# A change to a kernel

A Trainium2 kernel in raw Bass. Each change is traced through the code before it is run; then its result is given, and at the end why.

## The inputs

From the reference program:

~~~python
D_MODEL = 1024
BATCH = 1
SEQ = 1024
DEPTH = 2
EPS = 1e-6
D_MIX = D_MODEL
SSD_HEADS = 8
SSD_HEAD_DIM = 64
SSD_INNER = SSD_HEADS * SSD_HEAD_DIM
SSD_GROUPS = 2
SSD_HPG = SSD_HEADS // SSD_GROUPS
SSD_STATE = 128
SSD_CONV = 4
SSD_CHUNK = 128
SSD_XBC = SSD_INNER + 2 * SSD_GROUPS * SSD_STATE
DT_MIN = 0.001
DT_MAX = 0.1
MLA_HEADS = 4
MLA_NOPE = 64
MLA_ROPE = 32
MLA_V = 64
MLA_Q_RANK = 256
MLA_KV_RANK = 128
ROPE_THETA = 10000.0
MAX_POS_OFFSET = 1024
SWA_HEADS = 4
SWA_KV_HEADS = 2
SWA_HEAD_DIM = 64
WINDOW = 128
ATTN_BLOCK = 128
SSD_IN = SSD_INNER + SSD_XBC + SSD_HEADS
MLA_IN = MLA_Q_RANK + MLA_KV_RANK + MLA_ROPE
SWA_IN = (SWA_HEADS + 2 * SWA_KV_HEADS) * SWA_HEAD_DIM
D_IN = SSD_IN + MLA_IN + SWA_IN
D_FF = 2816
FFN_CONV = 3
kernel_name = "hybrid_ssd_mla_swa_convffn_adaln"
~~~

The reference program's inputs, by name, type and shape:

~~~text
x: float32 [1, 1024, 1024]
c: float32 [1, 1024]
positions: int32 [1, 1024]
ada_w: float32 [2, 1024, 6144]
ada_b: float32 [2, 6144]
norm1_g: float32 [2, 1024]
norm2_g: float32 [2, 1024]
w_in: float32 [2, 1024, 2472]
ssd_conv_w: float32 [2, 4, 1024]
ssd_conv_b: float32 [2, 1024]
ssd_dt_bias: float32 [2, 8]
ssd_a_log: float32 [2, 8]
ssd_d: float32 [2, 8]
ssd_norm_g: float32 [2, 512]
mla_q_norm_g: float32 [2, 256]
mla_w_uq: float32 [2, 256, 384]
mla_kv_norm_g: float32 [2, 128]
mla_w_ukv: float32 [2, 128, 512]
swa_sinks: float32 [2, 4]
w_out: float32 [2, 1024, 1024]
ffn_w_up: float32 [2, 1024, 5632]
ffn_conv_w: float32 [2, 3, 5632]
ffn_conv_b: float32 [2, 5632]
ffn_w_down: float32 [2, 2816, 1024]
final_norm_g: float32 [1024]
~~~

## The kernel

This version passes the check below. Parts that the changes do not touch are left out, as marked.

~~~python
from contextlib import ExitStack
import numpy as np
import concourse.bass as bass
from concourse import mybir
F32 = mybir.dt.float32
F32R = mybir.dt.float32r
I32 = mybir.dt.int32
ALU = mybir.AluOpType
ACT = mybir.ActivationFunctionType
AX = mybir.AxisListType
P = 128
T = 1024
D = 1024
KT = D // P
DEPTH = 2
EPS = 1e-6
HALF = 512
BLK = 128
NB = T // BLK
SSD_HEADS, SSD_INNER, SSD_XBC = 8, 512, 1024
MLA_H, MLA_NOPE, MLA_ROPE, MLA_V = 4, 64, 32, 64
MLA_QR, MLA_KVR = 256, 128
# ... lines 23 to 34 left out
MLA_SCALE = float((MLA_NOPE + MLA_ROPE) ** -0.5)
# ... lines 36 to 49 stand in the diff
     [(0, COL_DT, 8), (64, COL_KR, 32), (96, COL_KR + 16, 16), (112, COL_KR, 16)]]
# ... lines 51 to 53 left out
T_MISC, T_XBC, T_Z = 4, 8, 16
# ... lines 55 to 58 left out
R_N1, R_N2, R_ADAB, R_CW, R_CB, R_SN, R_QN, R_KN, R_END = 0, 8, 16, 64, 96, 104, 108, 110, 111
FR = 88
def build(nc, x, c, positions, ada_w, ada_b, norm1_g, norm2_g, w_in, ssd_conv_w, ssd_conv_b,
# ... lines 62 to 64 left out
    K = 1024
    base = 16512
    at = {"x": base, "h": base + 32 * K, "hl": base + 96 * K, "raw": base + 112 * K,
          "e": base + 120 * K, "f": base + 184 * K}
    def place(name, shape, dt, offset):
        return nc.alloc_sbuf_tensor_at(name, shape, dt, offset=offset)
# ... lines 71 to 77 left out
    xT = place("xT", [P, KT, T], F32, at["x"])
    hHi = place("hHi", [P, KT, T], F32R, at["h"])
    hLo = place("hLo", [P, KT, T], F32R, at["h"] + 32 * K)
    raw = [place(f"raw{s}", [P, 1024], F32, at["raw"] + 4 * K * s) for s in range(2)]
    wHi = [place(f"wHi{s}", [P, 1024], F32R, at["hl"] + 8 * K * s) for s in range(2)]
    wLo = [place(f"wLo{s}", [P, 1024], F32R, at["hl"] + 8 * K * s + 4 * K) for s in range(2)]
    nt = [place(f"nt{i}", [P, T], F32, at["f"] + 4 * K * i) for i in range(4)]
    cs = place("cs", [P, T], F32, at["f"] + 16 * K)
    E = [at["e"] + 4 * K * i for i in range(16)]
# ... lines 87 to 89 left out
    sv = place("swaV", [P, T], F32, E[3])
    misc = place("misc", [P, T], F32, E[4])
    cq = place("cq", [P, 2, T], F32, E[5])
    ckv = place("ckv", [P, T], F32, E[7])
    xbc = place("xbc", [P, 8, T], F32, E[8])
    zs = place("zs", [P, 4, T], F32, X4)
    sHi = place("swaHi", [P, 2, T], F32R, E[4])
    sLo = place("swaLo", [P, 2, T], F32R, E[6])
    mHi = place("mlaHi", [P, 2, T], F32R, E[0])
# ... lines 99 to 113 stand in the diff
    pt = [place(f"probT{i}", [P, T], F32, at["hl"] + 8 * K + 4 * K * i) for i in range(2)]
    xd = place("xdt", [P, NB, 8, 64], F32, R[0])
    xe = place("xdtEnd", [P, NB, 8, 64], F32, R[4])
    bt = [place(f"Btok{g}", [P, NB, P], F32, R[8 + g]) for g in range(2)]
    Mt = [place(f"Mt{i}", [P, 4, P], F32, R[10] + 2 * K * i) for i in range(2)]
# ... lines 119 to 124 stand in the diff
    dte = place("dte", [P, NB, 8], F32, R[14] + 1280 + 512)
    gHi = [[place(f"gHi{q}{k}", [P, T], F32R, E[4 * q + 2 * k]) for k in range(2)] for q in range(2)]
# ... lines 127 to 129 left out
    ident = small("ident", [P, P])
    band = small("band", [P, 2, P])
    caus01 = small("caus01", [P, P])
    prm = small("prm", [P, R_END + 1])
    ffp = small("ffp", [P, 2 * FR])
    mod = small("mod", [P, ADA_TILES])
    scl = small("scl", [P, 2, KT])
    cact = small("cact", [P, KT])
# ... lines 138 to 142 left out
    rst = small("rst", [P, 16])
    fng = small("fng", [P, KT])
    bank = [nc.alloc_psum_tensor(f"bank{i}", [P, 1024], F32) for i in range(4)]
    def half(pair, i):
        return bank[pair][:, HALF * i:HALF * (i + 1)]
    xtail = nc.dram_tensor("xtail", [P, 4, T], F32, kind="Internal").ap()
# ... lines 149 to 165 left out
    with ExitStack() as st:
# ... lines 167 to 169 left out
        with nc.Block() as block:
# ... lines 171 to 230 left out
            def _(dve):
# ... lines 232 to 255 left out
                for i in range(2 * KT):
                    g, k = divmod(i, KT)
                    if k == 0:
                        ins = dve.tensor_scalar(adas[g][:], adaw[i][:], cact[:, 0:1], None, ALU.mult)
                    else:
                        dve.wait_ge(s["ada_done"], i)
                        ins = dve.scalar_tensor_tensor(out=adas[g][:], in0=adaw[i][:], scalar=cact[:, k:k + 1], in1=adas[g][:],
                                                       op0=ALU.mult, op1=ALU.add)
                    ins.then_inc(s["ada_done"], 1)
# ... lines 265 to 271 stand in the diff
        misc_clear dt_abs dt_exp dt_sum dt_ln dt_ready
        mn_sq mn_sum mn_rstd mn_dve mp_full mp_q mp_kv rope_dve
# ... lines 274 to 280 stand in the diff
        def of_layer(w):
            return w[bass.ds(layer, 1)]
        w_in_l, ada_l, out_l = of_layer(w_in), of_layer(ada_w), of_layer(w_out)
# ... lines 284 to 290 left out
        def run_mlp(eng, up, finish, down):
# ... lines 292 to 309 left out
            finish(NG - 1, 0)
# ... lines 311 to 317 stand in the diff
            if u >= 4 * MLA_H:
# ... lines 319 to 337 left out
        with nc.Block() as block:
            @block.sync
            def _(sp):
# ... lines 341 to 355 left out
                def load_pack(n, kind, m):
# ... lines 357 to 359 left out
                    sem = s[f"raw_loaded{n % 2}"]
                    dst = raw[n % 2][:].rearrange("p (k m) -> p k m", k=KT)
                    if kind == "win":
                        w = w_in_l.rearrange("o (k p) m -> p (o k) m", p=P)
                        for a, b, width in WIN_COLS[m]:
                            sp.dma_start(dst[:, :, a:a + width], w[:, :, b:b + width]).then_inc(sem, 16)
                    else:
                        w = out_l.rearrange("o (k p) m -> p (o k) m", p=P)
# ... lines 368 to 374 stand in the diff
                        else:
# ... lines 376 to 393 stand in the diff
                        sp.wait_ge(s["sd_y"], NB)
                        sp.dma_start(xT[:, 4:8, :], xtail).then_inc(s["tail_loaded"], 16)
# ... lines 396 to 418 left out
                    eng.tensor_tensor(wLo[slot][:], raw[slot][:], fview(wHi[slot][:]), ALU.subtract).then_inc(s["split_lo"], 1)
# ... lines 420 to 442 left out
            @block.tensor
# ... lines 444 to 458 stand in the diff
                pe.transpose(bank[3][:, 0:R_END], nt[3][0:R_END, 0:P], ident[0:R_END, 0:R_END])
# ... lines 460 to 465 left out
                def norm_sum(i):
# ... lines 467 to 471 left out
                    for b in range(NB):
# ... lines 473 to 537 stand in the diff
                    for h in range(SWA_H):
                        r = slice(64 * (h // 2), 64 * (h // 2) + 64)
                        o = bank[i % 2][:, h * 256 + (0 if i else BLK):(h + 1) * 256]
                        last = mm(o, sq[r, h % 2, i * BLK:(i + 1) * BLK], sk[r, lo:(i + 1) * BLK], start=True, stop=True)
# ... lines 542 to 547 stand in the diff
                    for h in range(SWA_H):
# ... lines 549 to 551 left out
                    last.then_inc(s["sw_t"], 1)
# ... lines 553 to 562 stand in the diff
                                      svt[:, i - 1 + b, (h // 2) * 64:(h // 2) * 64 + 64], start=b == (0 if i else 1), stop=b == 1)
# ... lines 564 to 607 left out
                def ml_out(u):
                    i, h = divmod(u, MLA_H)
# ... lines 610 to 617 stand in the diff
                    last.then_inc(s["ml_o"], 1)
# ... lines 619 to 628 left out
                        to_features(u // 4 - 1, "ml_x", "ml_lo", "ml_y")
# ... lines 630 to 636 stand in the diff
                pe.wait_ge(s["sd_c"], 1)
                pe.wait_ge(s["ml_lo"], NB)
                mm(half(3, 1)[:, 0:64], ident[:, P - 1:P].to_broadcast([P, P]), adt[:, :, 0:8], start=True, stop=True).then_inc(s["sd_t"], 1)
# ... lines 640 to 649 left out
                for g in range(2):
                    pe.wait_ge(s["sd_xd"], 3 + g)
# ... lines 652 to 657 stand in the diff
# ... lines 658 to 666 left out
# ... lines 667 to 675 stand in the diff
                def sd_back(v):
                    ch, g = divmod(v, 2)
                    if g == 0:
                        pe.wait_ge(s["sd_h"], 1 + 2 * ch)
# ... lines 680 to 691 left out
                for v in range(2 * NB):
# ... lines 693 to 730 stand in the diff
                        j, col = m // 4, (m % 4) * P
                        if m % 4 == 0:
                            pe.wait_ge(s["split_lo"], down_pack(G) + j + 1)
# ... lines 734 to 753 left out
# ... lines 754 to 768 stand in the diff
                            pool.wait_ge(s["ada_prod"], r - j)
                            pool.wait_ge(s["ada_used"], r)
                            pool.tensor_tensor(acc, acc, w, ALU.add).then_inc(s["ada_used"], 1)
# ... lines 772 to 785 left out
# ... lines 786 to 793 stand in the diff
                        act.wait_ge(s["x_updated"], k + 1)
# ... lines 795 to 813 left out
                def silu_of(j):
                    act.wait_ge(s[f"pair_free{j % 2}"], (T_XBC + j) // 2 + 1)
                    A(xbc[:, j, :], xbc[:, j, :], ACT.Silu).then_inc(s["xbc_act"], 1)
                for n in range(N_WIN):
# ... lines 818 to 823 stand in the diff
                        dst = ([sq[:, 0, :], sq[:, 1, :], sk[:], sv[:], misc[:], cq[:, 0, :], cq[:, 1, :], ckv[:]])[m]
# ... lines 825 to 830 stand in the diff
                            A(hp[:, 1:2], hp[:, 1:2], ACT.Exp).then_inc(s["dt_exp"], 1)
                            act.wait_ge(s["dt_sum"], 1)
                            A(nt[3][0:8, :], nt[2][0:8, :], ACT.Ln).then_inc(s["dt_ln"], 1)
# ... lines 834 to 839 left out
                    else:
                        if m == T_Z:
# ... lines 842 to 864 stand in the diff
# ... lines 865 to 897 left out
                for u in range(4 * NB):
# ... lines 899 to 901 left out
# ... lines 902 to 907 stand in the diff
                A(aend[:], half(3, 1)[:, 0:64].rearrange("p (b r) -> p b r", b=NB), ACT.Copy).then_inc(s["sd_c"], 1)
                act.wait_ge(s["sd_c"], 2)
                A(dec[:], aend[:], ACT.Exp).then_inc(s["sd_c"], 1)
# ... lines 911 to 915 left out
                for v in range(2 * NB):
                    ch, g = divmod(v, 2)
# ... lines 918 to 924 left out
# ... lines 925 to 937 stand in the diff
# ... lines 938 to 965 left out
            def _(dve):
# ... lines 967 to 998 left out
                dve.tensor_tensor(mod[:, 0:ADA_FIRST], mod[:, 0:ADA_FIRST], prm[:, R_ADAB:R_ADAB + ADA_FIRST], ALU.add).then_inc(s["mod_first"], 1)
# ... lines 1000 to 1003 left out
                def dt_work():
# ... lines 1005 to 1024 left out
                    for b in range(NB):
# ... lines 1026 to 1033 stand in the diff
                    for d in (1, 2, 3):
                        if d > 1:
                            dve.wait_ge(s["conv_tap"], 2 * j + d - 1)
                        col = R_CW + (3 - d) * 8 + j
# ... lines 1038 to 1062 stand in the diff
                    dve.tensor_tensor(qh[h][a, :], ps[a, :], cs[a, :], ALU.mult).then_inc(s["mp_q"], 1)
                    dve.wait_ge(s["mp_q"], 3 * h + 2)
                    dve.tensor_tensor(qh[h][a, :], qh[h][a, :], rt[a, :], ALU.add).then_inc(s["mp_q"], 1)
# ... lines 1066 to 1135 left out
                for u in range(4 * NB):
# ... lines 1137 to 1140 left out
                        ml_norm(u // 4 - 1)
# ... lines 1142 to 1151 stand in the diff
                dve.wait_ge(s["sd_c"], 2)
                dve.tensor_tensor(dte[:], aend[:], adt[:, :, 0:8], ALU.subtract).then_inc(s["sd_xe0"], 1)
                dve.memset(hst[0][:], 0.0).then_inc(s["sd_h"], 1)
# ... lines 1155 to 1176 left out
                    dve.tensor_tensor(Mt[v % 2][:], Mt[v % 2][:], cbm[v % 2][:].unsqueeze(1).to_broadcast([P, 4, P]), ALU.mult).then_inc(s["sd_M"], 1)
# ... lines 1178 to 1182 left out
                    dve.tensor_tensor(new[:], old[:], dec[:, ch, :].unsqueeze(2).to_broadcast([P, 8, 64]), ALU.mult).then_inc(s["sd_h"], 1)
                    dve.wait_ge(s["sd_h"], 2 + 2 * ch)
                    dve.wait_ge(s["sd_st"], 2 * ch + 2)
                    dve.tensor_tensor(new[:], new[:], half(ch % 2, 1).rearrange("p (h d) -> p h d", h=8), ALU.add).then_inc(s["sd_h"], 1)
# ... lines 1187 to 1193 left out
                    dve.tensor_tensor(xbc[:, 0:4, c0], xbc[:, 0:4, c0], zs[:, :, c0], ALU.mult).then_inc(s["sd_y"], 1)
                for v in range(2 * NB):
                    mix(v)
                    if v % 2:
                        if v // 2 < NB - 1:
                            next_state(v // 2)
# ... lines 1200 to 1215 stand in the diff
                    dve.wait_ge(s["pack_used"], N_OUT0 + m + 1)
                    if m == 4:
                        dve.wait_ge(s["tail_loaded"], 16)
# ... lines 1219 to 1290 left out
                    dve.tensor_tensor(nt[2][:], nt[2][:], nt[k % 2][:], ALU.add).then_inc(s["acc"], 1)
# ... lines 1292 to 1349 left out
~~~

## The check

Each version is built for the chip and then run in the instruction-level simulator with its race detector on. The run must end, and the outputs must be finite and agree with the reference within bounds. A version can fail by a data race, a semaphore race, a deadlock, NaN or inf, wrong values, a read of memory that it has not written, or a refusal by the build. The simulator fills memory that was never written with NaN and refuses most reads of bytes that still belong to an earlier tile.

## Change 1, to the kernel above

~~~diff
--- before.py
+++ after.py
@@ -36,14 +36,14 @@
 SWA_SCALE = float(SWA_D ** -0.5)
 NEG = -1.0e30
 N_WIN = 20
-ADA_SCAN = (2, 6, 12)
+ADA_AT = (1, 6, 7)
 PACKS = [("win", t) for t in range(N_WIN)] + [("out", m) for m in range(KT)]
 N_PRE = len(PACKS)
 N_OUT0 = N_PRE - KT
 WIN_AT = {PACKS[n][1]: n for n in range(N_PRE) if PACKS[n][0] == "win"}
 ADA_FIRST = 2 * KT
 ADA_TILES = 6 * KT
-ADA_PACKS = ADA_TILES
+ADA_PACKS = 4 * KT
 WIN_COLS = (
     [[(0, COL_SQ, 64), (64, COL_SQ + 128, 64)], [(0, COL_SQ + 64, 64), (64, COL_SQ + 192, 64)],
      [(0, COL_SK, 128)], [(0, COL_SV, 128)],
@@ -99,15 +99,15 @@
     mLo = place("mlaLo", [P, 2, T], F32R, E[2])
     yHi = place("ssdHi", [P, 4, T], F32R, E[12])
     yLo = place("ssdLo", [P, 4, T], F32R, E[8])
-    adaAcc = nt[0:2]
+    adaE = [place(f"adaE{k}", [P, D], F32, E[8 + k]) for k in range(KT)]
     R = [at["h"] + 4 * K * i for i in range(16)]
     qh = [place(f"mlaQ{h}", [P, T], F32, R[h]) for h in range(4)]
     kh = [place(f"mlaK{h}", [P, T], F32, R[4 + h]) for h in range(4)]
     vt = place("mlaV", [P, NB, 256], F32, R[8])
-    svt = place("swaVtok", [P, NB, P], F32, R[10])
+    svt = place("swaVtok", [P, NB, P], F32, E[3])
     rt = place("ropeTmp", [P, T], F32, R[11])
-    wuq = place("wuq", [P, 2, MLA_H, P], F32, R[12])
-    wukv = place("wukv", [P, MLA_H, P], F32, R[13])
+    wuq = place("wuq", [P, 2, MLA_H, P], F32, at["f"] + 12 * K)
+    wukv = place("wukv", [P, MLA_H, P], F32, at["f"] + 8 * K)
     otok = [place(f"otok{i}", [P, 256], F32, R[14] + K * i) for i in range(2)]
     stat = place("stat", [P, 3, 6, 4], F32, R[15])
     pr = [place(f"prob{i}", [P, T], F32, at["hl"] + 4 * K * i) for i in range(2)]
@@ -119,6 +119,7 @@
     Cs = [place(f"Cdec{i}", [P, 4, P], F32, R[11] + 2 * K * i) for i in range(2)]
     hst = [place(f"hstate{i}", [P, 8, 64], F32, R[12] + 2 * K * i) for i in range(2)]
     cbm = [place(f"cbm{i}", [P, P], F32, R[13] + 512 * i) for i in range(2)]
+    sqc = [place(f"sqc{i}", [P, 4, P], F32, R[15] + 2 * K * i) for i in range(2)]
     adt = place("adt", [P, NB, 40], F32, R[14])
     aend = place("aend", [P, NB, 8], F32, R[14] + 1280)
     dec = place("dec", [P, NB, 8], F32, R[14] + 1280 + 256)
@@ -265,7 +266,7 @@
                 dve.wait_ge(s["ada_sum"], 2)
                 dve.tensor_copy(mod[:, 0:ADA_FIRST], bank[2][:, 0:ADA_FIRST])
     names = """raw_loaded0 raw_loaded1 split_hi split_lo pack_used params_loaded uproj_loaded
-        tail_saved tail_loaded params_transposed params_copied mod_first mod_rest ada_loaded0 ada_loaded1 ada_part ada_used ada_prod dve_step act_step
+        tail_saved tail_loaded params_transposed params_copied mod_first mod_rest ada_loaded0 ada_loaded1 ada_early ada_early_loaded0 ada_early_loaded1 ada_part ada_used ada_prod dve_step act_step
         n1_sq n1_acc n1_sum n1_rstd n1_spread n1_scaled n1_hi n1_lo
         n2_sq n2_acc n2_sum n2_rstd n2_spread n2_scaled n2_hi n2_lo
         pair_free0 pair_free1 conv_base conv_tap xbc_act
@@ -274,7 +275,7 @@
         sw_vt sw_vcopied sw_s sw_m sw_n sw_e sw_t sw_ca sw_cd sw_o sw_x sw_y sw_hi sw_lo
         ml_s ml_n ml_e ml_t ml_ca ml_cd ml_o ml_x ml_y ml_hi ml_lo
         sd_xe sd_xe0 sd_t sd_c sd_xt sd_xd sd_bt sd_bc sd_cb sd_seg sd_dec sd_M sd_yd sd_eb sd_cs sd_st sd_y
-        sd_h sd_sq sd_ss sd_rstd sd_rd sd_hi sd_lo
+        sd_h sd_sq sd_ss sd_rstd sd_spread sd_rd sd_hi sd_lo
         x_updated down_full down_free0 down_free1 up_base up_tap up_silu up_mul up_hi up_lo""".split()
     with nc.Fori(0, DEPTH) as layer, ExitStack() as st:
         s = sems(st, names)
@@ -311,7 +312,7 @@
             down(NG - 2, 1, ("down", NG - 1))
             down(NG - 1, 0, None)
         def ada_at(j):
-            return half(3, 0)[:, 256 + KT * j:256 + KT * (j + 1)] if j < 3 else half(2, 0)[:, 256 + KT * (j - 3):256 + KT * (j - 2)]
+            return (half(3, 1) if j < 2 else half(3, 0))[:, 256 + KT * j:256 + KT * (j + 1)]
         def nothing(G, par):
             pass
         def copiers(u):
@@ -368,7 +369,7 @@
                         sp.dma_start(dst, w[:, :, m * P:(m + 1) * P]).then_inc(sem, 16)
                 def load_ada():
                     for r in range(ADA_PACKS):
-                        j, k = divmod(r, KT)
+                        j, k = 2 + r // KT, r % KT
                         if r < 2:
                             sp.wait_ge(s["split_hi"], N_WIN - 1 + r)
                             sp.wait_ge(s["split_lo"], N_WIN - 1 + r)
@@ -376,18 +377,27 @@
                             sp.wait_ge(s["ada_used"], r - 1)
                         w, col = (ada_l, (j + 2) * D) if j < 4 else (ada_next, (j - 4) * D)
                         sp.dma_start(raw[r % 2][:], w[:, k * P:(k + 1) * P, col:col + D].rearrange("o p m -> (o p) m")).then_inc(s[f"ada_loaded{r % 2}"], 16)
+                def load_early(j):
+                    for k in range(KT):
+                        if j:
+                            sp.wait_ge(s["ada_early"], k + 1)
+                        sp.dma_start(adaE[k][:], ada_l[:, k * P:(k + 1) * P, (j + 2) * D:(j + 3) * D].rearrange("o p m -> (o p) m")).then_inc(s[f"ada_early_loaded{j}"], 16)
                 for n, (kind, m) in enumerate(PACKS):
-                    if kind == "win" and m == T_XBC:
-                        sp.wait_ge(s["n1_lo"], KT)
-                        sp.dma_start(xtail, xT[:, 4:8, :]).then_inc(s["tail_saved"], 16)
-                    if n == N_OUT0:
-                        sp.wait_ge(s["pack_used"], N_OUT0)
+                    if kind == "win" and m in (2, 4):
+                        load_early(m // 2 - 1)
+                    if kind == "win" and m == N_WIN - 2:
+                        sp.wait_ge(s["dt_ready"], 1)
+                        sp.wait_ge(s["mn_sum"], 1)
                         for k in range(2):
                             wq = of_layer(mla_w_uq)[:, k * P:(k + 1) * P, :].rearrange("o p (h d) -> p (o h) d", h=MLA_H)
                             sp.dma_start(wuq[:, k, :, 0:96], wq).then_inc(s["uproj_loaded"], 16)
                             sp.dma_start(wuq[:, k, :, 96:112], wq[:, :, 80:96]).then_inc(s["uproj_loaded"], 16)
                             sp.dma_start(wuq[:, k, :, 112:128], wq[:, :, 64:80]).then_inc(s["uproj_loaded"], 16)
                         sp.dma_start(wukv[:], of_layer(mla_w_ukv).rearrange("o p (h d) -> p (o h) d", h=MLA_H)).then_inc(s["uproj_loaded"], 16)
+                    if kind == "win" and m == T_XBC:
+                        sp.wait_ge(s["n1_lo"], KT)
+                        sp.dma_start(xtail, xT[:, 4:8, :]).then_inc(s["tail_saved"], 16)
+                    if n == N_OUT0:
                         load_ada()
                         sp.wait_ge(s["ada_used"], ADA_PACKS)
                     if n == N_OUT0 + 2:
@@ -444,15 +454,31 @@
             def _(pe):
                 mm = pe.matmul
                 ones = caus01[:, P - 1:P]
-                def dense(pair, w_hi, w_lo, r_hi, r_lo, kts, k_ready=None):
+                def dense_step(pair, k, w_hi, w_lo, r_hi, r_lo, first, last_k):
+                    for q, (w, r) in enumerate(((w_hi, r_hi), (w_hi, r_lo), (w_lo, r_hi))):
+                        for hf in range(2):
+                            last = mm(half(pair, hf), w(k), r(k)[:, HALF * hf:HALF * (hf + 1)],
+                                      start=first and q == 0, stop=last_k and q == 2)
+                    return last
+                def dense(pair, w_hi, w_lo, r_hi, r_lo, kts):
                     for k in range(kts):
-                        if k_ready is not None:
-                            pe.wait_ge(s[k_ready], k + 1)
-                        for q, (w, r) in enumerate(((w_hi, r_hi), (w_hi, r_lo), (w_lo, r_hi))):
-                            for hf in range(2):
-                                last = mm(half(pair, hf), w(k), r(k)[:, HALF * hf:HALF * (hf + 1)],
-                                          start=k == 0 and q == 0, stop=k == kts - 1 and q == 2)
+                        last = dense_step(pair, k, w_hi, w_lo, r_hi, r_lo, k == 0, k == kts - 1)
                     return last
+                def dense_two(n0, r_hi, r_lo, ks, k_ready):
+                    for t, k in [(0, ks[0]), (0, ks[1])] + [(t, ks[i + 2 - 2 * t]) for i in range(KT - 2) for t in (0, 1)] + [(1, ks[-2]), (1, ks[-1])]:
+                        if t == 0 and k in k_ready:
+                            pe.wait_ge(s[k_ready[k][0]], k_ready[k][1])
+                        if k == ks[0]:
+                            pe.wait_ge(s["split_lo"], n0 + t + 1)
+                        last = dense_step(t, k, tile_of(t, wHi), tile_of(t, wLo), r_hi, r_lo, k == ks[0], k == ks[-1])
+                        if k == ks[-1]:
+                            last.then_inc(s["pack_used"], 1)
+                def tile_of(n, w):
+                    return lambda k: w[n % 2][:, k * P:(k + 1) * P]
+                def h_hi(k):
+                    return hHi[:, k, :]
+                def h_lo(k):
+                    return hLo[:, k, :]
                 def spread(out_, column):
                     return mm(out_, column.to_broadcast([P, P]), ident[:], start=True, stop=True)
                 pe.wait_ge(s["params_loaded"], 16 * 15)
@@ -473,65 +499,63 @@
                         last = spread(bank[2][:, b * P:(b + 1) * P], rst[:, b:b + 1])
                     last.then_inc(s[f"n{i}_spread"], 1)
                 def ada_sum(j):
-                    pe.wait_ge(s["ada_used"], KT * (j + 1))
+                    pe.wait_ge(s["ada_early" if j < 2 else "ada_used"], KT * (j % 2 + 1 if j < 2 else j - 1))
                     for m in range(KT):
-                        last = mm(ada_at(j)[:, m:m + 1], adaAcc[j % 2][:, m * P:(m + 1) * P],
+                        last = mm(ada_at(j)[:, m:m + 1], nt[(2 if j < 2 else 0) + j % 2][:, m * P:(m + 1) * P],
                                   caus01[:, P - 1:P], start=True, stop=True)
                     last.then_inc(s["ada_part"], 1)
-                def tile_of(n, w):
-                    return lambda k: w[n % 2][:, k * P:(k + 1) * P]
                 norm_sum(1)
-                for n, (kind, m) in enumerate(PACKS[:N_OUT0]):
-                    pe.wait_ge(s["split_lo"], n + 1)
-                    if m >= 2:
-                        pe.wait_ge(s[f"pair_free{m % 2}"], m // 2)
-                    dense(m % 2, tile_of(n, wHi), tile_of(n, wLo), lambda k: hHi[:, k, :], lambda k: hLo[:, k, :],
-                          KT, "n1_lo" if m == 0 else None).then_inc(s["pack_used"], 1)
+                dense_two(0, h_hi, h_lo, range(KT), {k: ("n1_lo", k + 1) for k in range(KT)})
+                for m in range(2, N_WIN):
+                    pe.wait_ge(s["split_lo"], m + 1)
+                    pe.wait_ge(s[f"pair_free{m % 2}"], m // 2)
+                    dense(m % 2, tile_of(m, wHi), tile_of(m, wLo), h_hi, h_lo, KT).then_inc(s["pack_used"], 1)
+                    if m == 4:
+                        pe.wait_ge(s["params_copied"], 4)
+                        ada_sum(0)
+                        ada_sum(1)
+                    if m == 13:
+                        pe.wait_ge(s["mn_sq"], 3)
+                        for b in range(NB):
+                            for k in range(2):
+                                mm(half(2, 0)[:, b:b + 1], nt[k][:, b * P:(b + 1) * P], ones, start=k == 0, stop=k == 1)
+                            last = mm(half(2, 0)[:, NB + b:NB + b + 1], nt[2][:, b * P:(b + 1) * P], ones, start=True, stop=True)
+                        last.then_inc(s["mn_sum"], 1)
+                    if m == 15:
+                        pe.wait_ge(s["mod_rest"], 1)
+                        pe.wait_ge(s["mn_rstd"], 3)
+                        for b in range(2 * NB):
+                            last = spread(bank[2 + b // NB][:, (b % NB) * P:(b % NB + 1) * P], rst[:, b:b + 1])
+                        last.then_inc(s["mn_sum"], 1)
+                    if m == 17:
+                        pe.wait_ge(s["mn_dve"], 3)
+                        for b in range(NB):
+                            last = pe.transpose(bank[3][:, b * P:(b + 1) * P], sv[:, b * P:(b + 1) * P], ident[:])
+                        last.then_inc(s["sw_vt"], 1)
                 pe.wait_ge(s["pair_free0"], 10)
                 pe.wait_ge(s["pair_free1"], 10)
-                pe.wait_ge(s["mn_sq"], 2)
-                for b in range(NB):
-                    for k in range(2):
-                        mm(half(0, 0)[:, b:b + 1], nt[k][:, b * P:(b + 1) * P], ones, start=k == 0, stop=k == 1)
-                pe.wait_ge(s["mn_sq"], 3)
-                for b in range(NB):
-                    last = mm(half(0, 0)[:, NB + b:NB + b + 1], nt[2][:, b * P:(b + 1) * P], ones, start=True, stop=True)
-                last.then_inc(s["mn_sum"], 1)
-                pe.wait_ge(s["mn_rstd"], 3)
-                for b in range(2 * NB):
-                    last = spread(bank[1 + b // NB][:, (b % NB) * P:(b % NB + 1) * P], rst[:, b:b + 1])
-                last.then_inc(s["mn_sum"], 1)
-                pe.wait_ge(s["params_copied"], 4)
-                for b in range(NB):
-                    last = pe.transpose(bank[3][:, b * P:(b + 1) * P], sv[:, b * P:(b + 1) * P], ident[:])
-                last.then_inc(s["sw_vt"], 1)
                 pe.wait_ge(s["uproj_loaded"], 16 * 7)
-                pe.wait_ge(s["mn_dve"], 2)
+                pe.wait_ge(s["sw_vcopied"], 1)
                 for h in range(MLA_H):
-                    if h >= 2:
-                        pe.wait_ge(s["mp_q"], 3 * (h - 1))
-                        pe.wait_ge(s["mp_kv"], h - 1)
                     for hf in range(2):
                         for k in range(2):
-                            last = mm(half(h % 2, hf), wuq[:, k, h, :], cq[:, k, HALF * hf:HALF * (hf + 1)], start=k == 0, stop=k == 1)
+                            last = mm(half(h, hf), wuq[:, k, h, :], cq[:, k, HALF * hf:HALF * (hf + 1)], start=k == 0, stop=k == 1)
                     last.then_inc(s["mp_full"], 1)
-                pe.wait_ge(s["mn_dve"], 3)
                 for h in range(MLA_H):
-                    pe.wait_ge(s["mp_kv"], 3 + h)
-                    if h < 2:
-                        pe.wait_ge(s["mp_q"], 3 * (3 + h))
+                    pe.wait_ge(s["mp_kv"], h + 1)
+                    pe.wait_ge(s["mp_q"], 3 * (h + 1))
                     for hf in range(2):
-                        last = mm(bank[h % 2][0:64, HALF * hf:HALF * (hf + 1)], wukv[:, h, 0:64], ckv[:, HALF * hf:HALF * (hf + 1)], start=True, stop=True)
+                        last = mm(bank[h][0:64, HALF * hf:HALF * (hf + 1)], wukv[:, h, 0:64], ckv[:, HALF * hf:HALF * (hf + 1)], start=True, stop=True)
                     last.then_inc(s["mp_full"], 1)
                 for u in range(2):
                     pe.wait_ge(s["mp_kv"], 7 + u)
                     for b in range(4 * u, 4 * u + 4):
-                        last = mm(bank[u][:, (b % 4) * 256:(b % 4 + 1) * 256], ckv[:, b * P:(b + 1) * P], wukv[:, :, 64:128],
+                        last = mm(bank[2 + u][:, (b % 4) * 256:(b % 4 + 1) * 256], ckv[:, b * P:(b + 1) * P], wukv[:, :, 64:128],
                                   start=True, stop=True)
                     last.then_inc(s["mp_full"], 1)
                 def sw_scores(i):
                     if i < 2:
-                        pe.wait_ge(s["mp_kv"], 9 + i)
+                        pe.wait_ge(s["mp_kv"], 5 + i)
                     else:
                         pe.wait_ge(s["sw_m"], i - 1)
                     lo = max(i - 1, 0) * BLK
@@ -542,6 +566,8 @@
                     last.then_inc(s["sw_s"], 1)
                 def sw_transposes(i):
                     pe.wait_ge(s["sw_e"], i + 1)
+                    if i == 0:
+                        pe.wait_ge(s["mp_kv"], 10)
                     if i >= 1:
                         pe.wait_ge(s["sw_ca"], i)
                         pe.wait_ge(s["sw_cd"], i)
@@ -553,10 +579,10 @@
                 def sw_out(i):
                     pe.wait_ge(s["sw_ca"], i + 1)
                     pe.wait_ge(s["sw_cd"], i + 1)
-                    if i == 0:
-                        pe.wait_ge(s["sw_vcopied"], 1)
-                    else:
+                    if i >= 1:
                         pe.wait_ge(s["sw_x"], i)
+                    if i == 4:
+                        ada_sum(2)
                     for h in range(SWA_H):
                         for b in range(0 if i else 1, 2):
                             last = mm(half(3, 0)[:, h * 64:(h + 1) * 64], pt[i % 2][:, (2 * h + b) * P:(2 * h + b + 1) * P],
@@ -610,8 +636,8 @@
                     copies_done(pe, u)
                     if h == 0:
                         pe.wait_ge(s["ml_x" if i else "sw_x"], i if i else NB)
-                        if i in (0, 4, 6):
-                            ada_sum((0, 4, 6).index(i))
+                        if i in ADA_AT:
+                            ada_sum(3 + ADA_AT.index(i))
                     for b in range(i + 1):
                         last = mm(half(3, 0)[:, h * 64:(h + 1) * 64], pt[u % 2][:, b * P:(b + 1) * P],
                                   vt[:, b, h * 64:(h + 1) * 64], start=b == 0, stop=b == i)
@@ -630,7 +656,7 @@
                 ml_out(4 * NB - 1)
                 to_features(NB - 1, "ml_x", "ml_lo", "ml_y")
                 pe.wait_ge(s["dt_ready"], 1)
-                pe.wait_ge(s["mod_rest"], 1)
+                pe.wait_ge(s["mod_rest"], 3)
                 for b in range(NB):
                     last = pe.transpose(half(3, 0)[:, b * 40:(b + 1) * 40], cs[0:40, b * P:(b + 1) * P], ident[0:40, 0:40])
                 last.then_inc(s["sd_t"], 1)
@@ -652,6 +678,12 @@
                     for b in range(NB):
                         last = pe.transpose(bank[g][:, b * P:(b + 1) * P], xbc[:, 4 + g, b * P:(b + 1) * P], ident[:])
                     last.then_inc(s["sd_xt"], 1)
+                def square_sums(ch):
+                    pe.wait_ge(s["sd_sq"], ch + 1)
+                    for g in range(2):
+                        for k in range(2):
+                            last = mm(half(2, 1)[:, 256 + NB * g + ch:257 + NB * g + ch], sqc[ch % 2][:, 2 * g + k, :], ones, start=k == 0, stop=k == 1)
+                    last.then_inc(s["sd_ss"], 1)
                 def sd_front(v):
                     ch, g = divmod(v, 2)
                     c0 = slice(ch * BLK, (ch + 1) * BLK)
@@ -667,9 +699,11 @@
                     last.then_inc(s["sd_bc"], 1)
                     if v >= 2:
                         pe.wait_ge(s["sd_M"], v - 1)
-                    if v in ADA_SCAN:
-                        ada_sum(3 + ADA_SCAN.index(v))
+                    if v % 2 and ch >= 4:
+                        square_sums(ch - 4)
                     mm(half(2, v % 2)[:, 0:P], xbc[:, 4 + g, c0], xbc[:, 6 + g, c0], start=True, stop=True).then_inc(s["sd_cb"], 1)
+                    if ch == NB - 1:
+                        return
                     if g == 0 and ch >= 2:
                         pe.wait_ge(s["sd_h"], 2 * ch - 1)
                     mm(half(ch % 2, 1)[:, g * 256:(g + 1) * 256], bt[g][:, ch, :], xe[:, ch, 4 * g:4 * g + 4, :], start=True, stop=True).then_inc(s["sd_st"], 1)
@@ -693,38 +727,32 @@
                     sd_back(v)
                     if v + 2 < 2 * NB:
                         sd_front(v + 2)
-                for g in range(2):
-                    pe.wait_ge(s["sd_sq"], 2 * g + 2)
-                    for b in range(NB):
-                        for k in range(2):
-                            last = mm(half(2, 1)[:, 256 + NB * g + b:257 + NB * g + b], nt[2 * g + k][:, b * P:(b + 1) * P], ones,
-                                      start=k == 0, stop=k == 1)
-                last.then_inc(s["sd_ss"], 1)
+                pe.wait_ge(s["sd_M"], 2 * NB)
+                for ch in range(NB - 4, NB):
+                    square_sums(ch)
+                y_hi = [yHi[:, j, :] for j in range(4)] + [mHi[:, j, :] for j in range(2)] + [sHi[:, j, :] for j in range(2)]
+                y_lo = [yLo[:, j, :] for j in range(4)] + [mLo[:, j, :] for j in range(2)] + [sLo[:, j, :] for j in range(2)]
                 pe.wait_ge(s["sd_rstd"], 2)
                 for b in range(2 * NB):
-                    last = spread(bank[b // NB][:, (b % NB) * P:(b % NB + 1) * P], rst[:, b:b + 1])
-                last.then_inc(s["sd_ss"], 1)
-                y_hi = [yHi[:, j, :] for j in range(4)] + [mHi[:, j, :] for j in range(2)] + [sHi[:, j, :] for j in range(2)]
-                y_lo = [yLo[:, j, :] for j in range(4)] + [mLo[:, j, :] for j in range(2)] + [sLo[:, j, :] for j in range(2)]
-                for m in range(KT):
+                    last = spread(bank[2 + b // NB][:, (b % NB) * P:(b % NB + 1) * P], rst[:, b:b + 1])
+                last.then_inc(s["sd_spread"], 1)
+                pe.wait_ge(s["sd_h"], 2 * NB - 1)
+                dense_two(N_OUT0, lambda k: y_hi[k], lambda k: y_lo[k], [4, 5, 6, 7, 0, 1, 2, 3], {k: ("sd_lo", k + 1) for k in range(4)})
+                for m in range(2, KT):
                     n = N_OUT0 + m
                     pe.wait_ge(s["split_lo"], n + 1)
-                    if m == 0:
-                        pe.wait_ge(s["sd_lo"], 4)
-                    if m >= 2:
-                        pe.wait_ge(s["x_updated"], m - 1)
+                    pe.wait_ge(s["x_updated"], m - 1)
                     dense(m % 2, tile_of(n, wHi), tile_of(n, wLo), lambda k: y_hi[k], lambda k: y_lo[k], KT).then_inc(s["pack_used"], 1)
                 pe.wait_ge(s["x_updated"], KT)
                 norm_sum(2)
                 def up(G, par, nxt):
                     first = type(G) is int and G == 0
-                    for j in range(4):
+                    if first:
+                        dense_two(N_PRE, h_hi, h_lo, range(KT), {k: ("n2_lo", k + 1) for k in range(KT)})
+                    for j in range(2 if first else 0, 4):
                         pe.wait_ge(s["split_lo"], up_pack(G) + j + 1)
-                        if not (first and j < 2):
-                            pe.wait_ge(s["up_tap"], 8 * G + 2 * j - 2)
-                        dense(j % 2, lambda k: wHi[j % 2][:, k * P:(k + 1) * P], lambda k: wLo[j % 2][:, k * P:(k + 1) * P],
-                              lambda k: hHi[:, k, :], lambda k: hLo[:, k, :], KT,
-                              "n2_lo" if first and j == 0 else None).then_inc(s["pack_used"], 1)
+                        pe.wait_ge(s["up_tap"], 8 * G + 2 * j - 2)
+                        dense(j % 2, tile_of(j, wHi), tile_of(j, wLo), h_hi, h_lo, KT).then_inc(s["pack_used"], 1)
                 def down(G, par, nxt):
                     pe.wait_ge(s["up_lo"], 2 * G + 2)
                     for m in range(KT):
@@ -754,15 +782,15 @@
             @block.gpsimd
             def _(pool):
                 def ada_products():
-                    pool.wait_ge(s["mn_dve"], 3)
+                    pool.wait_ge(s["mn_sum"], 1)
                     for r in range(ADA_PACKS):
                         j, k = divmod(r, KT)
-                        acc, w = adaAcc[j % 2][:], raw[r % 2][:]
+                        acc, w = nt[j % 2][:], raw[r % 2][:]
                         pool.wait_ge(s[f"ada_loaded{r % 2}"], 16 * (r // 2 + 1))
                         ck = cact[:, k:k + 1].to_broadcast([P, D])
                         if k == 0:
                             if j >= 2:
-                                pool.wait_ge(s["ada_part"], j - 1)
+                                pool.wait_ge(s["ada_part"], j + 1)
                             pool.tensor_tensor(acc, w, ck, ALU.mult).then_inc(s["ada_used"], 1)
                         else:
                             pool.tensor_tensor(w, w, ck, ALU.mult).then_inc(s["ada_prod"], 1)
@@ -786,8 +814,8 @@
             @block.scalar
             def _(act):
                 A = act.activation
-                def root(sums, dst, n, sum_sem, sem):
-                    act.wait_ge(s[sum_sem], 1)
+                def root(sums, dst, n, sum_sem, sem, count=1):
+                    act.wait_ge(s[sum_sem], count)
                     A(dst, sums, ACT.Sqrt, bias=eps[:], scale=1.0 / n).then_inc(s[sem], 1)
                 def norm_squares(i, k):
                     if i == 2:
@@ -818,6 +846,16 @@
                     if n + 2 < N_WIN:
                         split_pre(act, n + 2)
                     m = n
+                    if m == 12:
+                        act.wait_ge(s["dt_ready"], 1)
+                        for k, src in enumerate((cq[:, 0, :], cq[:, 1, :], ckv[:])):
+                            A(nt[k][:], src, ACT.Square).then_inc(s["mn_sq"], 1)
+                    if m == 15:
+                        root(half(2, 0)[:, 0:NB], rst[:, 0:NB], MLA_QR, "mn_sum", "mn_rstd")
+                        root(half(2, 0)[:, NB:2 * NB], rst[:, NB:2 * NB], MLA_KVR, "mn_sum", "mn_rstd")
+                    if m == 19:
+                        act.wait_ge(s["sw_vt"], 1)
+                        A(svt[:], bank[3][:].rearrange("p (b d) -> p b d", b=NB), ACT.Copy).then_inc(s["sw_vcopied"], 1)
                     act.wait_ge(s["pack_used"], n + 1)
                     ps, free = bank[m % 2][:], s[f"pair_free{m % 2}"]
                     if m < T_XBC:
@@ -825,6 +863,7 @@
                         A(dst, ps, ACT.Copy).then_inc(free, 1)
                         if m == T_MISC + 1:
                             act.wait_ge(s["pair_free0"], 3)
+                            act.wait_ge(s["ada_part"], 2)
                             A(nt[0][0:8, :], misc[0:8, :], ACT.Abs, bias=hp[:, 0:1]).then_inc(s["dt_abs"], 1)
                             act.wait_ge(s["dt_abs"], 1)
                             A(nt[1][0:8, :], nt[0][0:8, :], ACT.Exp, scale=-1.0).then_inc(s["dt_exp"], 1)
@@ -842,23 +881,15 @@
                             silu_of(7)
                             act.wait_ge(s["tail_saved"], 16)
                         A(zs[:, m - T_Z, :], ps, ACT.Silu).then_inc(free, 1)
-                act.wait_ge(s["dt_ready"], 1)
-                for k, src in enumerate((cq[:, 0, :], cq[:, 1, :], ckv[:])):
-                    act.wait_ge(s[f"pair_free{(5 + k) % 2}"], (5 + k) // 2 + 1)
-                    A(nt[k][:], src, ACT.Square).then_inc(s["mn_sq"], 1)
-                root(half(0, 0)[:, 0:NB], rst[:, 0:NB], MLA_QR, "mn_sum", "mn_rstd")
-                root(half(0, 0)[:, NB:2 * NB], rst[:, NB:2 * NB], MLA_KVR, "mn_sum", "mn_rstd")
-                act.wait_ge(s["sw_vt"], 1)
-                A(svt[:], bank[3][:].rearrange("p (b d) -> p b d", b=NB), ACT.Copy).then_inc(s["sw_vcopied"], 1)
                 for h in range(MLA_H):
                     act.wait_ge(s["mp_full"], h + 1)
-                    A(qh[h][0:64, :], bank[h % 2][0:64, :], ACT.Copy).then_inc(s["mp_kv"], 1)
+                    A(qh[h][0:64, :], bank[h][0:64, :], ACT.Copy).then_inc(s["mp_kv"], 1)
                 for h in range(MLA_H):
                     act.wait_ge(s["mp_full"], 5 + h)
-                    A(kh[h][0:64, :], bank[h % 2][0:64, :], ACT.Copy).then_inc(s["mp_kv"], 1)
+                    A(kh[h][0:64, :], bank[h][0:64, :], ACT.Copy).then_inc(s["mp_kv"], 1)
                 for u in range(2):
                     act.wait_ge(s["mp_full"], 9 + u)
-                    A(vt[:, 4 * u:4 * u + 4, :], bank[u][:].rearrange("p (b d) -> p b d", b=4), ACT.Copy).then_inc(s["mp_kv"], 1)
+                    A(vt[:, 4 * u:4 * u + 4, :], bank[2 + u][:].rearrange("p (b d) -> p b d", b=4), ACT.Copy).then_inc(s["mp_kv"], 1)
                 def y_hi(i, y_sem, hi_sem, dst):
                     act.wait_ge(s[y_sem], i + 1)
                     A(dst[:, :, i * BLK:(i + 1) * BLK], half(3, 1)[:, 0:256].rearrange("p (k t) -> p k t", k=2), ACT.Copy).then_inc(s[hi_sem], 1)
@@ -902,6 +933,11 @@
                     if u % 4 == 3 and u > 4:
                         y_hi(u // 4 - 1, "ml_y", "ml_hi", mHi)
                 y_hi(NB - 1, "ml_y", "ml_hi", mHi)
+                def chunk_square(ch):
+                    act.wait_ge(s["sd_y"], ch + 1)
+                    if ch >= 2:
+                        act.wait_ge(s["sd_ss"], ch - 1)
+                    A(sqc[ch % 2][:], xbc[:, 0:4, ch * BLK:(ch + 1) * BLK], ACT.Square).then_inc(s["sd_sq"], 1)
                 act.wait_ge(s["sd_t"], 1)
                 A(adt[:], half(3, 0)[:, 0:320].rearrange("p (b r) -> p b r", b=NB), ACT.Copy).then_inc(s["sd_c"], 1)
                 act.wait_ge(s["sd_t"], 2)
@@ -925,13 +961,13 @@
                     A(Cs[v % 2][:], half(v % 2, 0).rearrange("p (q l) -> p q l", q=4), ACT.Exp).then_inc(s["sd_eb"], 1)
                     act.wait_ge(s["sd_seg"], v + 1)
                     A(Mt[v % 2][:], Mt[v % 2][:], ACT.Exp, scale=-1.0).then_inc(s["sd_dec"], 1)
-                act.wait_ge(s["sd_y"], NB)
-                act.wait_ge(s["ada_part"], 6)
+                    if g and ch >= 2:
+                        chunk_square(ch - 2)
                 for n in range(2):
                     split_pre(act, N_OUT0 + n)
-                for j in range(4):
-                    A(nt[j][:], xbc[:, j, :], ACT.Square).then_inc(s["sd_sq"], 1)
-                root(half(2, 1)[:, 256:256 + 2 * NB], rst[:], SSD_INNER // 2, "sd_ss", "sd_rstd")
+                for ch in (NB - 2, NB - 1):
+                    chunk_square(ch)
+                root(half(2, 1)[:, 256:256 + 2 * NB], rst[:], SSD_INNER // 2, "sd_ss", "sd_rstd", NB)
                 for j in range(4):
                     act.wait_ge(s["sd_rd"], j + 1)
                     A(yHi[:, j, :], xbc[:, j, :], ACT.Copy).then_inc(s["sd_hi"], 1)
@@ -1026,8 +1062,25 @@
                         c0 = slice(b * BLK, (b + 1) * BLK)
                         last = dve.tensor_tensor_scan(cs[0:8, c0], n0[:, c0], n1[:, c0], 0.0, ALU.mult, ALU.add)
                     last.then_inc(s["dt_ready"], 1)
+                for r in range(2 * KT):
+                    j, k = divmod(r, KT)
+                    acc = nt[2 + j]
+                    if k == 0:
+                        dve.wait_ge(s[f"ada_early_loaded{j}"], 16 * KT)
+                        ins = dve.tensor_scalar(acc[:], adaE[k][:], cact[:, 0:1], None, ALU.mult)
+                    else:
+                        dve.wait_ge(s["ada_early"], r)
+                        ins = dve.scalar_tensor_tensor(out=acc[:], in0=adaE[k][:], scalar=cact[:, k:k + 1], in1=acc[:],
+                                                       op0=ALU.mult, op1=ALU.add)
+                    ins.then_inc(s["ada_early"], 1)
+                dve.wait_ge(s["ada_part"], 2)
+                dve.tensor_tensor(mod[:, 2 * KT:4 * KT], half(3, 1)[:, 256:256 + 2 * KT], prm[:, R_ADAB + 2 * KT:R_ADAB + 4 * KT],
+                                  ALU.add).then_inc(s["mod_rest"], 1)
                 dt_work()
                 for j in range(8):
+                    if j == 7:
+                        dve.wait_ge(s["mn_rstd"], 2)
+                        dve.reciprocal(rst[:], rst[:]).then_inc(s["mn_rstd"], 1)
                     m = T_XBC + j
                     ps = bank[m % 2]
                     dve.wait_ge(s["conv_base"], j + 1)
@@ -1038,25 +1091,24 @@
                         ins = dve.scalar_tensor_tensor(out=xbc[:, j, d:T], in0=ps[:, 0:T - d], scalar=prm[:, col:col + 1],
                                                        in1=xbc[:, j, d:T], op0=ALU.mult, op1=ALU.add)
                         ins.then_inc(s["conv_tap"] if d < 3 else s[f"pair_free{m % 2}"], 1)
-                dve.wait_ge(s["mn_rstd"], 2)
-                dve.reciprocal(rst[:], rst[:]).then_inc(s["mn_rstd"], 1)
                 dve.wait_ge(s["mn_sum"], 2)
                 for k in range(2):
-                    dve.scalar_tensor_tensor(out=cq[:, k, :], in0=cq[:, k, :], scalar=prm[:, R_QN + k:R_QN + k + 1], in1=bank[1][:],
+                    dve.scalar_tensor_tensor(out=cq[:, k, :], in0=cq[:, k, :], scalar=prm[:, R_QN + k:R_QN + k + 1], in1=bank[2][:],
                                              op0=ALU.mult, op1=ALU.mult).then_inc(s["mn_dve"], 1)
-                dve.scalar_tensor_tensor(out=ckv[:], in0=ckv[:], scalar=prm[:, R_KN:R_KN + 1], in1=bank[2][:],
+                dve.scalar_tensor_tensor(out=ckv[:], in0=ckv[:], scalar=prm[:, R_KN:R_KN + 1], in1=bank[3][:],
                                          op0=ALU.mult, op1=ALU.mult).then_inc(s["mn_dve"], 1)
                 a, b = slice(64, 96), slice(96, 128)
                 def rope(ins, n):
                     ins.then_inc(s["rope_dve"], 1)
                     dve.wait_ge(s["rope_dve"], n)
-                rope(dve.tensor_tensor(rt[a, :], misc[b, :], cs[b, :], ALU.mult), 1)
-                rope(dve.tensor_tensor(kh[0][a, :], misc[a, :], cs[a, :], ALU.mult), 2)
-                for n, h in enumerate((1, 2, 3, 0)):
-                    rope(dve.tensor_tensor(kh[h][a, :], kh[0][a, :], rt[a, :], ALU.add), 3 + n)
+                rope(dve.tensor_tensor(misc[b, :], misc[b, :], cs[b, :], ALU.mult), 1)
+                rope(dve.tensor_tensor(misc[a, :], misc[a, :], cs[a, :], ALU.mult), 2)
+                dve.wait_ge(s["pack_used"], N_WIN)
+                for h in range(MLA_H):
+                    rope(dve.tensor_tensor(kh[h][a, :], misc[a, :], misc[b, :], ALU.add), 3 + h)
                 for h in range(MLA_H):
                     dve.wait_ge(s["mp_full"], h + 1)
-                    ps = bank[h % 2]
+                    ps = bank[h]
                     if h:
                         dve.wait_ge(s["mp_q"], 3 * h)
                     dve.tensor_tensor(rt[a, :], ps[b, :], cs[b, :], ALU.mult).then_inc(s["mp_q"], 1)
@@ -1142,10 +1194,11 @@
                     if u % 4 == 3 and u > 4:
                         y_lo(u // 4 - 1, "ml_hi", "ml_lo", mHi, mLo)
                 ml_norm(NB - 1)
-                dve.wait_ge(s["ada_part"], 3)
-                dve.tensor_tensor(mod[:, 2 * KT:5 * KT], half(3, 0)[:, 256:256 + 3 * KT], prm[:, R_ADAB + 2 * KT:R_ADAB + 5 * KT],
+                dve.wait_ge(s["ada_part"], 6)
+                dve.tensor_tensor(mod[:, 4 * KT:6 * KT], half(3, 0)[:, 256 + 2 * KT:256 + 4 * KT], prm[:, R_ADAB + 4 * KT:R_ADAB + 6 * KT],
                                   ALU.add).then_inc(s["mod_rest"], 1)
-                dve.wait_ge(s["mod_rest"], 1)
+                dve.tensor_copy(mod[:, 0:2 * KT], half(3, 0)[:, 256 + 4 * KT:256 + 6 * KT]).then_inc(s["mod_rest"], 1)
+                dve.wait_ge(s["mod_rest"], 3)
                 link(dve.scalar_tensor_tensor(out=scl[:, 1, :], in0=mod[:, 4 * KT:5 * KT], scalar=1.0, in1=prm[:, R_N2:R_N2 + KT],
                                               op0=ALU.add, op1=ALU.mult))
                 y_lo(NB - 1, "ml_hi", "ml_lo", mHi, mLo)
@@ -1200,16 +1253,15 @@
                         if v > 1:
                             chunk_out(v // 2 - 1)
                 chunk_out(NB - 1)
-                dve.wait_ge(s["ada_part"], 6)
-                dve.tensor_tensor(mod[:, 5 * KT:6 * KT], half(2, 0)[:, 256:256 + KT], prm[:, R_ADAB + 5 * KT:R_ADAB + 6 * KT],
-                                  ALU.add).then_inc(s["mod_rest"], 1)
-                dve.tensor_copy(mod[:, 0:2 * KT], half(2, 0)[:, 256 + KT:256 + 3 * KT]).then_inc(s["mod_rest"], 1)
                 inverse(rst[:], "sd_rstd")
-                dve.wait_ge(s["sd_ss"], 2)
+                dve.wait_ge(s["sd_spread"], 1)
+                def ssd_scaled(j):
+                    dve.scalar_tensor_tensor(out=xbc[:, j, :], in0=xbc[:, j, :], scalar=prm[:, R_SN + j:R_SN + j + 1],
+                                             in1=bank[2 + j // 2][:], op0=ALU.mult, op1=ALU.mult).then_inc(s["sd_rd"], 1)
+                ssd_scaled(0)
                 for j in range(4):
-                    dve.scalar_tensor_tensor(out=xbc[:, j, :], in0=xbc[:, j, :], scalar=prm[:, R_SN + j:R_SN + j + 1],
-                                             in1=bank[j // 2][:], op0=ALU.mult, op1=ALU.mult).then_inc(s["sd_rd"], 1)
-                for j in range(4):
+                    if j < 3:
+                        ssd_scaled(j + 1)
                     dve.wait_ge(s["sd_hi"], j + 1)
                     dve.tensor_tensor(yLo[:, j, :], xbc[:, j, :], fview(yHi[:, j, :]), ALU.subtract).then_inc(s["sd_lo"], 1)
                 for m in range(KT):
~~~

### Trace

1. The hunks, in order.
- Constants: `ADA_AT = (1, 6, 7)`, `ADA_PACKS` 48 to 32.
- Layout: `adaE` on E[8..15] (xbc), `svt` onto E[3] (sv), `wuq` onto nt[3], `wukv` onto nt[2], `sqc` on R[15].
- Names: three `ada_early*` semaphores and `sd_spread`. `ada_at` now lies in half(3,1) and half(3,0).
- SP: `load_early` before packs 2 and 4; the up-projection load before pack 18; `load_ada` without its `pack_used` wait.
- PE: `dense_two`; early `ada_sum`; MLA norm sums, spreads and sv transposes inside the pack loop; MLA projections over four pairs; `square_sums` inside the scan; last state matmul skipped; spreads into pairs 2 and 3.
- Pool: start wait and `ada_part` count.
- ACT: squares at m=12, roots at 15, svt copy at 19, `chunk_square`.
- DVE: early ada products, reciprocal at j=7, rope rewritten on misc, mod written in other places, SSD scaling pipelined.

2. Early ada. `load_early(0)` issues eight DMAs, and DVE waits for `16 * KT` = 128, their whole total. r=0 writes nt[2]; r=1 waits `ada_early` 1. SP's second load of adaE[k] waits k+1, so r=k has read the slot. r=8 waits `ada_early_loaded1` 128 and starts nt[3]. Does xbc get written too early over adaE? ACT waits `ada_part` 2 at m=5, PE raises that after `ada_early` 16, and ACT writes xbc from m=8. Closed. DVE reads half(3,1) after `ada_part` 2, and PE waits `mod_rest` 1 before spreading over that bank. Closed.

3. `dense_two(0, ...)`. The order is (0,0),(0,1),(0,2),(1,0),(0,3),(1,1),...,(0,7),(1,5),(1,6),(1,7). Pack 0 ends first, so `pack_used` counts in pack order. Groups t=0 and t=1 are in separate pairs, so neither start flag clears the other's bits. Closed.

4. MLA norm in the loop. The waits on `pair_free` before the squares are gone; is cq complete at m=12? PE's dense(8) waits `pair_free0` 4 and dense(9) waits `pair_free1` 4, and ACT has waited `pack_used` 10 by n=9, so evacuations 5, 6 and 7 are done. `dt_ready` frees nt[0..2]. At m=13 PE sums into half(2,0); at m=15 ACT's roots need `mn_sum` 1, and DVE's reciprocal at j=7 needs `mn_rstd` 2. Can PE's wait for `mn_rstd` 3 after dense(15) block these? Dense(15) needs `pair_free1` 7, met by j=5, and has already raised `pack_used`. No cycle. At m=17 `mn_dve` 3 frees bank pair 3 for the transposes.

5. `wuq` and `wukv` on nt[3] and nt[2]: the 4 KiB and 2 KiB fit their slots. SP waits `dt_ready` and `mn_sum` 1, after which the printed uses of those slots are over; Pool uses nt[0] and nt[1] only. Seven DMAs meet `16 * 7`. `svt` on E[3] is written after `sw_vt`, when sv has been read. Closed.

6. Late ada. r=0..31 gives j=2..5. Pool's local j=2 waits `ada_part` 3, which `ada_sum(2)` at sw_out(4) raises; j=3 waits 4, raised at ml i=1. `ada_sum(5)` at i=7 waits 32. DVE waits `ada_part` 6, and PE waits `mod_rest` 3 before reusing half(3,0). Columns 272..303 hold them beside 0..255. Closed.

7. Rope on DVE, with `a, b = slice(64, 96), slice(96, 128)`.
The old code wrote `rt[a, :]` from `misc[b, :]` and `cs[b, :]`, then added `kh[0][a, :]` and `rt[a, :]`. Each instruction's two inputs started on one partition: 96/96, 64/64, then 64/64. Only an output moved to another quadrant.
The new first two products, `misc[b, :]` by `cs[b, :]` and `misc[a, :]` by `cs[a, :]`, also have 96/96 and 64/64.
The new sum is `rope(dve.tensor_tensor(kh[h][a, :], misc[a, :], misc[b, :], ALU.add), 3 + h)`. Its inputs start at partition 64 and partition 96, and `misc` is placed in SBUF at E[4]. Is that legal?

8. The Trainium skill's VectorE page says that the compiler back end compares the start partitions of the SBUF inputs of a `tensor_tensor` and refuses the instruction with NCC_IBIR297 when they differ. Here 64 differs from 96, for all four heads. Neither input is in PSUM, so the comparison covers both. The later `ps[b, :]` by `cs[b, :]` has one PSUM input and 96/96; `qh[h][a, :]` plus `rt[a, :]` is 64/64. The four kh sums are the only printed offenders.

9. Would the sums be ordered, if accepted? Each product is awaited through `rope_dve`, and `pack_used` 20 precedes the writes to kh over hHi/hLo. The data would be right. The same page describes hangs behind such an instruction, but each sum is followed by a `rope_dve` wait, so the exposed case does not arise here. The fault is legality alone.

10. MLA projections. Pairs 0 and 1 are freed by `pair_free` 10, pair 2 by `mn_dve` 3, pair 3 by `sw_vcopied`. For keys PE waits `mp_kv` h+1 and `mp_q` 3(h+1) before it overwrites pair h. Values go to pairs 2 and 3 after `mp_kv` 7 and 8. `sw_scores` waits `mp_kv` 5 and 6 for pairs 0 and 1. Closed.

11. Scan sums. `chunk_square(c)` waits `sd_y` c+1 and, from c=2, `sd_ss` c-1. For c=5, ACT at v=15 needs `sd_ss` 4, raised by `square_sums(3)` in `sd_front(15)`, which waits `sd_sq` 4, raised at ACT v=13. For c=7, `sd_ss` 6 follows `sd_sq` 6, already raised. No cycle. PE writes half(2,1) after `sd_M` v-1, when the score block of v-2 has been consumed. The skipped last state leaves `sd_st` at 14, the largest printed wait. `sd_h` 15 is 1 + 2·7. Closed.

12. Output projection. Spreads go to pairs 2 and 3 after `sd_rstd` 2. `dense_two` starts with features 4..7, finished in the attention part, and waits `sd_lo` k+1 for 0..3. DVE's subtraction j waits `sd_hi` j+1, which follows `sd_rd` j+1. The MLP use waits `split_lo` for its second pack earlier than before; the lines that order that split are left out, so nothing is concluded there.

13. Weighing. The printed semaphore chains and reused buffers hold. The one definite fault is the `tensor_tensor` adding `misc[64:96]` and `misc[96:128]`, two SBUF inputs on different start partitions. It does not depend on a schedule and is met when the kernel is built, before any simulation. The forecast is a refusal by the build.

Verdict before the run: the build refuses it (chance of passing: 8 in 100).

### Result

The version passed the check.

## Why change 1 passed

A near version failed with a data race:

~~~text
RaceCondition: Single-core race (core 0)
READ(hLo_51) without proper synchronization with prior op WRITE(ropeTmp_95) which is DVE instruction #128, but this READ is only synchronized with DVE instructions through #121.
Prior Instruction I-8510 : DVE TensorTensor out=[dt.float32@ropeTmp_95_set+65536:[[1024, 32], [1, 1024]]] in=[dt.float32@misc_66_set+98304:[[1024, 32], [1, 1024]], dt.float32@cs_62_set+98304:[[1024, 32], [1, 1024]]] op=AluOpType.mult  update:S[rope_dve]++1
[cut]
~~~

From that version to this one:

~~~diff
--- before.py
+++ after.py
@@ -1102,8 +1102,9 @@
                     ins.then_inc(s["rope_dve"], 1)
                     dve.wait_ge(s["rope_dve"], n)
-                rope(dve.tensor_tensor(rt[a, :], misc[b, :], cs[b, :], ALU.mult), 1)
-                rope(dve.tensor_tensor(kh[0][a, :], misc[a, :], cs[a, :], ALU.mult), 2)
-                for n, h in enumerate((1, 2, 3, 0)):
-                    rope(dve.tensor_tensor(kh[h][a, :], kh[0][a, :], rt[a, :], ALU.add), 3 + n)
+                rope(dve.tensor_tensor(misc[b, :], misc[b, :], cs[b, :], ALU.mult), 1)
+                rope(dve.tensor_tensor(misc[a, :], misc[a, :], cs[a, :], ALU.mult), 2)
+                dve.wait_ge(s["pack_used"], N_WIN)
+                for h in range(MLA_H):
+                    rope(dve.tensor_tensor(kh[h][a, :], misc[a, :], misc[b, :], ALU.add), 3 + h)
                 for h in range(MLA_H):
                     dve.wait_ge(s["mp_full"], h + 1)
~~~

The riskiest place is the rope block on DVE, which now starts after the `mn_sum` 2 wait, while PE can still be in the last input packs. `rt` is R[11], at["h"] + 44 KiB, inside hLo (32 to 64 KiB). `kh` is R[4..7], 16 to 32 KiB, inside hHi.

The near version wrote `rt[a, :]` there with no wait on those packs. Its message names that write, `ropeTmp_95` from `misc_66` and `cs_62`, as unordered with a READ of `hLo_51`; the reader is likely a pack matmul on PE, which the cut message does not name.

This version puts both products back into `misc`, so neither product touches hHi or hLo. Then `dve.wait_ge(s["pack_used"], N_WIN)` stands before the first `kh` write: count 20 comes from the last matmul of the last input pack. Later `rt` writes wait `mp_full`, which PE raises after those packs. In the kernel before the change, rope stood behind `mn_sum` 2, which PE then raised only after all 20 packs. The deciding rule, from code and message: once the norm has filled hHi/hLo, a buffer laid over them must not be written before the last input pack has read them.

The trace in hindsight. Steps 8 and 13 and the verdict turned a compiler-back-end refusal (NCC_IBIR297, from the Trainium skill) into a forecast refusal by this check; the "one definite fault" of step 13 was no fault for it. The sum of `misc[a, :]` and `misc[b, :]` does start at 64 and 96, but the check's build accepted it, so this build did not refuse what the page says the compiler back end refuses. That this build refuses this pair as the page says was assumed. No chip run was made; the page still speaks against the operand there. Step 9 is right that the `rope_dve` wait after each sum keeps the page's hang rule from applying.

Step 9 also gave the real risk one clause and said `kh` lies over hHi/hLo; it lies over hHi only. It never asked why the products had left `rt`, which lies in hLo, and `kh[0]`, which lies in hHi: the printed layout and the moved `mn_sum` answer that. In step 11, `sd_sq` 4 is raised by `chunk_square(3)` at ACT v=11, not v=13; no cycle follows either way.

To carry over. When work moves ahead of the end of a matmul loop, compute the byte range of every temporary it writes, and require a wait that covers the loop's last read of those bytes before any write that overlaps the loop's operands. Keep a back-end refusal stated by the skill apart from what this check's build is known to refuse.
